# A change to a kernel

A Trainium2 kernel in raw Bass. Each change is traced through the code before it is run; then its result is given, and at the end why.

## The inputs

From the reference program:

~~~python
D_MODEL = 1024
BATCH = 1
SEQ = 512
DEPTH = 1
HEAD_DIM = 64
D_MIX = D_MODEL
A_HEADS = D_MIX // 2 // HEAD_DIM
A_KV = A_HEADS // 4
B_HEADS = D_MIX // 2 // HEAD_DIM
B_KV = B_HEADS // 4
D_A = A_HEADS * HEAD_DIM
D_B = B_HEADS * HEAD_DIM
KV_A = A_KV * HEAD_DIM
KV_B = B_KV * HEAD_DIM
N_HEADS_TOTAL = A_HEADS + B_HEADS
SWA_WINDOW = 128
ATTN_BLOCK = 128
CMP_LEN = 32
CMP_STRIDE = 16
CMP_HIDDEN = 256
SEL_LEN = 64
SEL_TOPK = 16
NSA_WINDOW = 512
NSA_Q_CHUNK = 32
N_NSA_BRANCHES = 3
N_BUCKETS = 32
MAX_DISTANCE = 128
FORCE_BONUS = 1e4
EPS = 1e-6
PROJ_SIZES = (D_A, KV_A, KV_A, D_A,
              D_B, KV_B, KV_B, KV_B, KV_B, KV_B, KV_B, D_B, B_HEADS * N_NSA_BRANCHES)
D_PROJ = sum(PROJ_SIZES)
DEPTH_2 = 2
GRID_W = 64
CTX_LEN = 256
N_MIXERS = 4
NORM_EPS = 1e-6
ROPE_THETA = 10000.0
BLOCK = 128
NEG_INF = -1e30
DIFF_HEADS = D_MODEL // (2 * HEAD_DIM)
DIFF_V_DIM = 2 * HEAD_DIM
DIFF_QK_WIDTH = 2 * DIFF_HEADS * HEAD_DIM
DIFF_V_WIDTH = DIFF_HEADS * DIFF_V_DIM
def setup_inputs(seed=0):
    out = dict(first_inputs(seed))
    for name, value in second_inputs(seed + 1).items():
        if name != "x":
            out[name + "_2"] = value
    return out
def setup_inputs(seed=0):
    import zlib
    import numpy as np
    out = dict(_drawn_inputs(seed))
    spreads = {}
    factors = {'b_ada': 8.0,
     'norm_gain': 5.069,
     'b_nsa_gate': 8.0,
     'q_gain_a': 8.0,
     'k_gain_a': 8.0,
     'sinks': 30.008,
     'q_gain_b': 8.0,
     'k_gain_cmp': 8.0,
     'k_gain_sel': 8.0,
     'k_gain_win': 8.0,
     'cmp_pos_k': 8.0,
     'w_cmp_k1': 4.762,
     'w_cmp_k2': 4.931,
     'rel_bias': 3.548,
     'diff_q_norm_2': 8.0,
     'diff_k_norm_2': 8.0,
     'diff_lam_q1_2': 64.0,
     'diff_lam_k1_2': 64.0,
     'diff_lam_q2_2': 8.0,
     'diff_lam_k2_2': 8.0,
     'diff_subln_2': 30.443,
     'norm2_2': 8.0}
    for name, (base, spread) in spreads.items():
        noise = np.random.default_rng([zlib.crc32(name.encode()), seed]).standard_normal(out[name].shape)
        drawn = base * np.exp(spread * noise) if base else spread * noise
        out[name] = jnp.asarray(drawn.astype(out[name].dtype))
    for name, factor in factors.items():
        out[name] = (out[name] * factor).astype(out[name].dtype)
    return out
~~~

## The kernel

This version passes the check below. Parts that the changes do not touch are left out, as marked.

~~~python
from contextlib import ExitStack
import numpy as np
import concourse.bass as bass
from concourse import mybir
F32 = mybir.dt.float32
F32R = mybir.dt.float32r
ALU = mybir.AluOpType
ACT = mybir.ActivationFunctionType
AX = mybir.AxisListType
P = 128
D = 1024
S = 512
CTX = 256
KEYS = S + CTX
KT = D // P
QT = S // P
# ... lines 17 to 20 left out
NCP = 32
# ... lines 22 to 32 left out
C_ID, C_BLK, C_ONE, C_ROT, C_MASK, C_HOT, C_HEAD, C_COS, C_SIN = 0, 128, 256, 384, 512, 768, 1408, 1424, 1680
C_KEEP = 768
C_ALL = 1936
STAGES = [
# ... lines 37 to 43 left out
    ("gate", 1, 1, 1, 0, 0),
    ("kvq", 1, 6, 6, 6, 5),
    ("att", 1, 12, 0, 42, 6),
    ("w_out2", 1, 4, 0, 0, 0),
    ("norm_b", 1, 0, 0, 1, 0),
    ("diff", 1, 24, 0, 0, 0),
    ("wo1", 1, 4, 0, 0, 0),
    ("wo2", 1, 4, 0, 0, 0),
    ("ada5", 1, 0, 0, 2, 0),
    ("norm_d", 1, 0, 0, 1, 0),
    ("up0", FT, 2, 2, 0, 0),
    ("ada6", 1, 0, 0, 4, 0),
    ("down0", 4, 6, 2, 0, 0),
    ("ada7a", 1, 0, 0, 1, 0),
    ("norm_e", 1, 0, 0, 1, 0),
    ("ada7b", 1, 0, 0, 1, 0),
    ("conv_in", 4, 6, 6, 0, 0),
    ("conv_out", 4, 2, 2, 0, 0),
    ("ada7c", 1, 0, 0, 1, 0),
# ... lines 63 to 69 stand in the diff
    g = t = u = n = 0
    out = {}
    for name, it, pg, pt, pu, pn in STAGES:
        out[name] = (g, t, u, n, pg, pt, pu, pn)
        g, t, u, n = g + it * pg, t + it * pt, u + it * pu, n + it * pn
    out["end"] = (g, t, u, n, 0, 0, 0, 0)
    return out
START = starts()
P_Z, P_DIFF, P_UP = START["z"][0], START["diff"][0], START["up0"][0]
SIDE_SLOT = 4
AHEAD = [START[name][0] for name in ("up0", "conv_in", "up1")]
def slot(p):
    for base in AHEAD:
        if base <= p < base + 2:
            return 9 + p - base
    if p == P_Z:
        return SIDE_SLOT
    if P_Z < p < P_DIFF:
        return (p - 1) % 2
# ... lines 89 to 158 left out
ATT = [(j, qt, g, 0) for j in range(4) for qt in range(QT) for g in range(2)]
N_A = len(ATT)
ATT += [(4 + j, qt, g, x) for j in range(4) for qt in range(QT) for x in (1, 2) for g in range(2)]
# ... lines 162 to 188 left out
class At:
    def __init__(self, stage, i=0):
        self.g0, self.t0, self.u0, self.n0, self.pg, self.pt, self.pu, self.pn = START[stage]
        self.i, self.stage = i, stage
    def first(self):
        return self.stage in AFTER_NORM and self.i == 0
    def panel(self, j):
        return self.g0 + j + self.pg * self.i
    def tile_round(self, t):
        return (self.t0 + t) // 2 + (self.pt // 2) * self.i
    def small(self, u):
        return self.u0 + u + self.pu * self.i
    def norm(self, n):
        return self.n0 + n + self.pn * self.i
def wait(eng, sem, value):
    if isinstance(value, int) and value <= 0:
        return
    eng.wait_ge(sem, value)
def hybrid_then_diff_conv(nc, ins, consts, dist_rows, dist_table, out):
    with ExitStack() as ctx:
        def sb(name, shape, dt=F32, stack=ctx):
            return stack.enter_context(nc.sbuf_tensor(name, shape, dt))
        def sem(name):
            return ctx.enter_context(nc.semaphore(name))
        H = sb("H", [P, KT, S])
        WS = sb("WS", [P, 2, 8, P])
        WH = sb("WH", [P, 2, 8, P], F32R)
        WL = sb("WL", [P, 2, 8, P], F32R)
        CN = sb("CN", [P, C_KEEP])
# ... lines 218 to 238 left out
        IDENT, BLK, ONES, ROT = (CN[:, c:c + P] for c in (C_ID, C_BLK, C_ONE, C_ROT))
        one = ExitStack()
        with ExitStack() as start_up:
            AB = sb("AB", [P, KT, 2 * D], F32, start_up)
            XS = sb("XS", [P, QT, D], F32, start_up)
# ... lines 244 to 253 left out
        ON = sb("ON", [P, QT, P], F32, one)
        OC = sb("OC", [P, QT, 2, HD], F32, one)
        GT = sb("GT", [P, QT, NGATE], F32, one)
# ... lines 257 to 272 left out
        VP = sb("VP", [P, 3, QT, P], F32, one)
# ... lines 274 to 323 left out
        OUT = sb("OUT", [P, QT, D], F32, five)
        five.close()
        G_QA, G_QB, G_DQ, G_SUB, G_LAM = range(5)
        PS = ctx.enter_context(nc.psum_tensor("PS", [P, 8, S], F32))
# ... lines 328 to 338 left out
        tile_done = sem("tile_done")
        acc_free = [sem(f"acc_free{b}") for b in range(2)]
# ... lines 341 to 356 left out
        gate_exp, gate_add, gate_out = sem("gate_exp"), sem("gate_add"), sem("gate_out")
        gate_turned, gate_in = sem("gate_turned"), sem("gate_in")
        cz_zero, zero_col, fill_free = (sem(n) for n in ("cz_zero", "zero_col", "fill_free"))
        qk_done, z_max, p_exp, pt_done, pt_out, pv_done, o_weight, o_first, o_out = (sem(n) for n in (
            "qk_done", "z_max", "p_exp", "pt_done", "pt_out", "pv_done", "o_weight", "o_first", "o_out"))
        c_keep = sem("c_keep")
        out_done, out_res = sem("out_done"), sem("out_res")
        table_a, table_b = sem("table_a"), [sem(f"table_b{i}") for i in range(2)]
        c_step, c_exp, c_out = sem("c_step"), sem("c_exp"), sem("c_out")
        y_hi, y_lo = sem("y_hi"), sem("y_lo")
        ctx_sq, ctx_ln, ctx_rs, ctx_out, ctx_scale, ctx_t, ctx_hi, ctx_lo = (sem(n) for n in (
            "ctx_sq", "ctx_ln", "ctx_rs", "ctx_out", "ctx_scale", "ctx_t", "ctx_hi", "ctx_lo"))
        tables, t_done, t_square, t_sum, t_ln, t_root, t_mul, t_rope, t_out, v_taken = (sem(n) for n in (
            "tables", "t_done", "t_square", "t_sum", "t_ln", "t_root", "t_mul", "t_rope", "t_out", "v_taken"))
        x_done, x_free = sem("x_done"), sem("x_free")
        d_half, d_qk, d_max, d_exp, d_rec, d_coef, d_out, d_pt, d_pto, d_pv = (sem(n) for n in (
            "d_half", "d_qk", "d_max", "d_exp", "d_rec", "d_coef", "d_out", "d_pt", "d_pto", "d_pv"))
        o_square, o_small, o_ln, o_root, o_scale, o_taken = (sem(n) for n in (
            "o_square", "o_small", "o_ln", "o_root", "o_scale", "o_taken"))
# ... lines 376 to 382 stand in the diff
            n = [it for name, it, *_ in STAGES if name == stage][0]
            for i in range(n):
                yield At(stage, i), not (stage == last_weights and i == n - 1)
        def one(tensor, i, f=1, o=0):
            if isinstance(i, int):
                return tensor[:, f * i + o, :]
            return tensor[:, bass.ds(f * i + o, 1), :].rearrange("p o c -> p (o c)")
        def view(t, *dims):
            return bass.AP(t.tensor, t.offset, [t.ap[0]] + [list(d) for d in dims])
        def weights(p):
            s = slot(p)
            if s == SIDE_SLOT:
                return MH.rearrange("p k (h c) -> p (k h) c", h=2), ML.rearrange("p k (h c) -> p (k h) c", h=2)
            if s >= 9:
                return NH[:, s - 9, :, :], NL[:, s - 9, :, :]
            if s >= 7:
                return QH[:, s - 7, :, :], QL[:, s - 7, :, :]
            return (WH[:, s, :, :], WL[:, s, :, :]) if s < 2 else (XH[:, s - 2, :, :], XL[:, s - 2, :, :])
        def head_at(act_in, hd):
# ... lines 402 to 408 left out
        def tile_ready(eng, n):
            if last_of_block(n):
                eng.wait_ge(w_used, used_by(P_DIFF + 2 * block_of(n) + 1))
            else:
                eng.wait_ge(t_done, sum(not last_of_block(m) for m in range(n + 1)))
        def tile_taken(eng, n):
            if TILES[n][1] == "V":
                eng.wait_ge(v_taken, n + 1 - turned_before(n))
            else:
                eng.wait_ge(t_mul, 2 * (turned_before(n) + 1))
        def tile_turned(eng, n):
            eng.wait_ge(x_done, TURNS.index(("T", n)) + 1)
# ... lines 421 to 424 left out
        def loads_of(p):
            n = 0
            for q in range(p % 2, p + 1, 2):
                four = P_DIFF <= q < P_DIFF + 24 and KINDS[(q - P_DIFF) // 6][(q - P_DIFF) // 2 % 3] != "V"
                kvq, att = At("kvq").g0, At("att").g0
                two = (0 <= q - At("z").g0 < 8 or 2 <= q - kvq < 6 or q - att in (0, 5, 6, 7, 8, 9, 10, 11)
                       or 0 <= q - At("w_out2").g0 < 4)
                n += 64 if four else 32 if two else 16
            return n
        def columns(w, c, n=P):
            c = slice(c, c + n) if isinstance(c, int) else bass.ds(c, n)
            return w.rearrange("(k p) n -> p k n", p=P)[:, :, c]
        def acc(a, t):
            return (a.t0 + t) % 2
        def bank_of(a, t):
            if a.first() and a.stage != "kcvc" and t < 2:
                return 2 + t
            return (a.t0 + t) % 2
        def wait_accs(eng, stage):
# ... lines 444 to 469 stand in the diff
            def twice(a):
                return bass.AP(a.tensor, a.offset, [[HD, 1], [0, 2], [1, HD]])
            rows = [(V_C, rows_of(ins["c"][0])), (V_C2, rows_of(ins["c_2"][0])), (V_CC, rows_of(ins["c_ctx_2"])),
                    (V_BADA, rows_of(ins["b_ada"][0])), (V_NG, rows_of(ins["norm_gain"][0])),
                    (V_N1, ins["norm1_2"].rearrange("l (r c) -> (l r) c", c=P)),
                    (V_N2, ins["norm2_2"].rearrange("l (r c) -> (l r) c", c=P)),
                    (V_CONV, ins["sc_conv_w_2"][0].rearrange("j (r c) -> (j r) c", c=P)),
                    (V_SUB, ins["diff_subln_2"]),
                    (V_ADAB, ins["ada_b_2"].rearrange("l (r c) -> (l r) c", c=P)),
                    (V_POSK, ins["cmp_pos_k"][0].rearrange("(m two) d -> m (two d)", two=2)),
                    (V_POSV, ins["cmp_pos_v"][0].rearrange("(m two) d -> m (two d)", two=2))]
            rows += [(V_LAM + j, ins[n]) for j, n in enumerate(
                ("diff_lam_q1_2", "diff_lam_k1_2", "diff_lam_q2_2", "diff_lam_k2_2"))]
            rows += [(v, twice(ins[n])) for v, n in (
                (V_QA, "q_gain_a"), (V_KA, "k_gain_a"), (V_QB, "q_gain_b"), (V_KCMP, "k_gain_cmp"),
                (V_KSEL, "k_gain_sel"), (V_KWIN, "k_gain_win"), (V_DQ, "diff_q_norm_2"), (V_DK, "diff_k_norm_2"))]
            return rows
        def rows_in(eng, share):
            for v, src in small_rows()[share::2]:
# ... lines 489 to 493 left out
                eng.dma_start(dst, src).then_inc(vec_in, 16)
        @block.sync
        def _(sp):
            sp.dma_start(CN[:, :], consts[:, 0:C_KEEP]).then_inc(const_in, 16)
            sp.wait_ge(vec_zero, 1)
            rows_in(sp, 0)
            sp.dma_start(HOT[:, :], consts[0:34, C_HOT:C_HOT + 640]).then_inc(row_in, 16)
            sp.dma_start(RB[0:32, :], ins["rel_bias"]).then_inc(row_in, 16)
            sp.dma_start(RB[32:34, :], consts[32:34, C_HEAD:C_HEAD + 16]).then_inc(row_in, 16)
            w_ada = ins["w_ada"][0].rearrange("(k p) n -> k p n", p=P)
            for k in range(KT):
                sp.dma_start(AB[:, k, :], w_ada[k, :, 0:2 * D]).then_inc(ada_loaded[k], 16)
            def panel(a, j, src, kts=8, cols=P):
                s = a.panel(j) % 2
                wait(sp, w_lo, 2 * (a.panel(j) - 1))
                sp.dma_start(WS[:, s, 0:kts, 0:cols], src).then_inc(w_loaded[s], 16)
# ... lines 510 to 513 left out
            for half in range(2):
                sp.dma_start(W2[:, 0, :, half * HD:(half + 1) * HD],
                             ins["w_cmp_k2"][0].rearrange("(c p) d -> p c d", p=P)).then_inc(w2_in, 16)
            sp.dma_start(W2[:, 1, :, 0:HD], ins["w_cmp_v2"][0].rearrange("(c p) d -> p c d", p=P)).then_inc(w2_in, 16)
            def hidden_in(q):
                w = ins[("w_cmp_k1", "w_cmp_v1")[q // 4]][0][4 * P * (q % 4):4 * P * (q % 4 + 1), :]
                wait(sp, m_lo, q)
                sp.dma_start(MW[:, :, :], w.rearrange("(k p) n -> p k n", p=P)).then_inc(m_loaded, 16)
            def head_pair(a, j, c):
                p = a.panel(j)
                wait(sp, w_lo, 2 * (p - 1))
                w = w_in.rearrange("(k p) n -> p k n", p=P)
                for g in range(2):
                    sp.dma_start(WS[:, p % 2, :, g * HD:(g + 1) * HD], w[:, :, c + 256 * g:c + 256 * g + HD])\
# ... lines 528 to 552 left out
            for half in range(2):
                for c in range(4):
                    p = At("att").panel(8 + c) if half == 0 else At("w_out2").panel(c)
                    wait(sp, w_lo, 2 * (p - 1))
                    stage = WS[:, p % 2, :, :].rearrange("p a b -> p (a b)").rearrange("p (k c) -> p k c", k=4)
                    for g in range(2):
                        sp.dma_start(stage[g * HD:(g + 1) * HD, :, :], w[half, g, :, :, 2 * P * c:2 * P * (c + 1)])\
                            .then_inc(w_loaded[p % 2], 16)
            w = ins["diff_w_qkv_2"][0].rearrange("(k p) n -> p k n", p=P)
            def staged(p, *parts):
                wait(sp, w_lo, 2 * (p - 1))
                stage = WS[:, p % 2, :, :].rearrange("p a b -> p (a b)").rearrange("p (k c) -> p k c", k=4)
                for c, n, src in parts:
                    sp.dma_start(stage[:, :, c:c + n], src).then_inc(w_loaded[p % 2], 16)
            for g in range(GROUPS):
                for kind, name in enumerate(KINDS[g]):
                    base = {"K": D, "V": 2 * D, "Q": 0}[name]
                    for half in range(2):
                        k = slice(4 * half, 4 * half + 4)
# ... lines 572 to 580 left out
                    staged(At("wo1").g0 + 4 * half + c, (0, 2 * P, w[:, 4 * half:4 * half + 4, 2 * P * c:2 * P * (c + 1)]))
            def ffn(l):
                w = ins["ffn_w_gate_up_2"][l]
                for a, _ in passes(sp, f"up{l}"):
                    panel(a, 0, columns(w, a.i * P))
                    panel(a, 1, columns(w, a.i * P + FF))
                w = ins["ffn_w_down_2"][l]
                for a, _ in passes(sp, f"down{l}"):
                    for j in range(2):
                        for k, kts in enumerate((8, 8, 6)):
                            panel(a, 3 * j + k, columns(w[k * D:k * D + kts * P, :], a.i * (2 * P) + j * P), kts)
            ffn(0)
            w = ins["sc_w_in_2"][0]
            for a, _ in passes(sp, "conv_in"):
                for j in range(2):
                    panel(a, 3 * j, columns(w, a.i * (2 * P) + (D + j * P)))
                    panel(a, 3 * j + 1, columns(w, a.i * (2 * P) + (2 * D + j * P)))
                    panel(a, 3 * j + 2, columns(w, (a.i + a.i + j) * P))
            for a, _ in passes(sp, "conv_out"):
# ... lines 600 to 606 stand in the diff
            pool.memset(EPSC[:, :], EPS).then_inc(eps_set, 1)
            pool.wait_ge(cs_ready, 1)
            pool.wait_ge(small_free, At("ada_a").small(0) + 1)
            pool.wait_ge(rows_out, 16)
            pool.memset(VCP[:, :, :], 0.0).then_inc(cz_zero, 1)
            pool.memset(KCN[:, :, :], 0.0).then_inc(cz_zero, 1)
            def load_part(i):
                n, k = divmod(i, KT)
                name, layer, q, _ = PARTS[n]
                if i >= A_SLOTS:
                    pool.wait_ge(part_sum, sums_done(i - A_SLOTS))
                w = ins[name][layer].rearrange("(k p) n -> k p n", p=P)
                pool.dma_start(AW[:, i % A_SLOTS, :], w[k, :, q * D:(q + 1) * D]).then_inc(part_in[i % A_SLOTS], 16)
            pool.wait_ge(w_lo, 2 * (At("z").panel(1) + 1))
            for i in range(A_SLOTS):
# ... lines 622 to 627 stand in the diff
            def take_panel(a, j):
                pe.wait_ge(w_lo, 2 * (a.panel(j) + 1))
                return slot(a.panel(j))
            def take_acc(a, t):
                b = (a.t0 + t) % 2
                second = a.stage in ("up0", "up1") and a.i == 1 or a.stage == "conv_in" and a.i == 0 and 2 <= t < 4
                wait(pe, acc_free[b], a.tile_round(t) - (1 if second else 0))
                return bank_of(a, t)
            def small_bank(a):
                return PS[:, SIDE if a.stage == "att" else SMALL, :]
            def take_small(a, u):
                wait(pe, small_free, a.small(u))
                return small_bank(a)
            def product(out_ap, s, act_hi, act_lo, ks, k0, start, stop, base=None):
                for k in ks:
                    if base is not None:
                        pe.wait_ge(f_lo, base + k0 + k + 1)
                    mm(out_ap, WL[:, s, k, :], act_hi(k0 + k), start=start and k == ks[0], stop=False)
                    mm(out_ap, WH[:, s, k, :], act_lo(k0 + k), start=False, stop=False)
# ... lines 647 to 650 left out
            def linear(a, j, t, hi, lo, ready=None, base=0):
                b = take_acc(a, t)
# ... lines 653 to 662 left out
            def linear_pair(a, hi, lo, base):
                for t in range(2):
                    take_panel(a, t)
                tiles = [(weights(a.panel(t)), take_acc(a, t)) for t in range(2)]
# ... lines 667 to 674 left out
            def turn_in(a, t, src, n):
                b = take_acc(a, t)
                for tt in range(n):
                    m = tp(PS[:, b, tt * P:(tt + 1) * P], src[:, tt, t * P:(t + 1) * P], IDENT)
                m.then_inc(tile_done, 1)
# ... lines 680 to 696 left out
            def square_sum(stage, count, beside=0):
                a = At(stage)
# ... lines 699 to 709 left out
            for k in range(2):
                take_small(a, k)
                tp(PS[:, SMALL, 0:P], VEC[:, k, :], IDENT).then_inc(small_done, 1)
# ... lines 713 to 724 left out
            for f in range(KT):
                turn_in(At("x_in"), f, XS, QT)
# ... lines 727 to 751 left out
            def turn_hidden():
                pe.wait_ge(hid_act, 2)
                for kv in range(2):
                    for ch in range(2):
                        c = (2 * kv + ch) * 2 * NC
                        m = tp(PS[:, 5, c:c + 2 * NC], HS[:, kv, ch * P:(ch + 1) * P], IDENT[0:2 * NC, 0:2 * NC])
# ... lines 758 to 778 left out
            s, b = take_panel(a, 0), take_acc(a, 0)
# ... lines 780 to 785 left out
            def turn_values(a, u):
                bank = take_small(a, u)
                for t in range(QT):
                    m = tp(bank[:, t * P:(t + 1) * P], VZ[:, t * P:(t + 1) * P], IDENT)
# ... lines 790 to 793 left out
            pe.wait_ge(acc_free[acc(At("gate"), 0)], At("gate").tile_round(0) + 1)
            for t in range(QT):
                m = tp(PS[:, 4, t * NGATE:(t + 1) * NGATE], GF[:, t * P:(t + 1) * P], IDENT[0:NGATE, 0:NGATE])
# ... lines 797 to 802 left out
            pe.wait_ge(acc_free[acc(a, 1)], a.tile_round(1) + 1)
# ... lines 804 to 815 left out
            def rows(g):
                return slice(g * HD, (g + 1) * HD)
# ... lines 818 to 828 left out
            def turn(v):
# ... lines 830 to 832 left out
                for j in range((k1 - k0) // P):
                    m = tp(PS[:, ROW + v % ROWS, j * P:(j + 1) * P], ZP[:, v % 4, j * P:(j + 1) * P], IDENT)
# ... lines 835 to 853 left out
            def turn_pair(pp):
                pe.wait_ge(o_out, pp + 1 if pp < 4 else 4 + 4 * (pp - 3))
                bank = take_small(att, att_small(f"y{pp}"))
                for qt in range(QT):
                    m = tp(bank[:, qt * P:(qt + 1) * P], ON[:, qt, :], IDENT)
                m.then_inc(small_done, 1)
            def compressed_logits(j):
                pe.wait_ge(nrm_out, att.norm(fill_norm(FILLS.index(("Q", j)))) + 1)
                bank = take_small(att, att_small(f"l{j}"))
                for g in range(2):
                    for qt in range(QT):
                        c = (g * QT + qt) * NCP
# ... lines 866 to 871 left out
            def compressed_turn(j, g):
                pe.wait_ge(c_exp, j + 1)
                bank = take_small(att, att_small(f"t{j}{g}"))
                for qt in range(QT):
                    m = tp(bank[0:NCP, qt * P:(qt + 1) * P], CE[:, g * QT + qt, :], IDENT)
                m.then_inc(small_done, 1)
            def compressed_weigh(j):
                bank = take_small(att, att_small(f"w{j}"))
                for qt in range(QT):
# ... lines 881 to 915 left out
            def turn_context(q):
                pe.wait_ge(ctx_out, 2)
                bank = take_small(att, att_small(f"c{q}"))
                for t in range(2):
                    for tt, x in enumerate((RAW, RS)):
                        flat, f = x[:, :, :].rearrange("p a n -> p (a n)"), 2 * q + t
                        m = tp(bank[:, t * CTX + tt * P:t * CTX + (tt + 1) * P], flat[:, f * P:(f + 1) * P], IDENT)
# ... lines 923 to 937 left out
            def mix_rows(bank, p, t, ks):
                wh, wl = weights(p)
                c = slice(P * (t % 2), P * (t % 2) + P)
# ... lines 941 to 998 left out
            def fill(n):
# ... lines 1000 to 1014 left out
                for half in range(2):
                    th, tl = (CAH, CAL) if a == 2 else (A2H, A2L)
                    tok = slice((2 * (a % 2) + half) * P, (2 * (a % 2) + half + 1) * P)
# ... lines 1018 to 1030 left out
            def turn(what):
# ... lines 1032 to 1041 left out
                for j in range(4):
# ... lines 1043 to 1047 left out
                    m = tp(PS[:, 1, j * P:(j + 1) * P], src, IDENT)
# ... lines 1049 to 1051 left out
            def diff_logits(u):
# ... lines 1053 to 1061 left out
                for m, k0, k1 in ((1, 0, CTX), (0, 0, S), (1, CTX, KEYS), (0, S, KEYS)):
                    c, h = 2 * S + m * KEYS, slice(m * HD, (m + 1) * HD)
# ... lines 1064 to 1070 left out
            def diff_turn(u):
# ... lines 1072 to 1074 left out
                for j in range(KEYS // P):
                    x = tp(FLAT[:, 5 * S + j * P:5 * S + (j + 1) * P], E[:, 0, j * P:(j + 1) * P], IDENT)
# ... lines 1077 to 1088 left out
            def out_tile(t, half, ks, bank):
# ... lines 1090 to 1092 left out
                for k in ks:
                    pe.wait_ge(y_lo, 8 + k + 1)
                    c = slice(P * (t % 2), P * (t % 2) + P)
# ... lines 1096 to 1131 left out
                        pe.wait_ge(d_exp, 2 * UNITS_D)
                        out_tile(0, 1, range(4, 7), WO2_BANK[0])
                    if u % 4 == 0:
                        turn(("O", u // 4 - 1))
                    diff_weigh(u)
            for t in range(1, WO2_AHEAD):
                if t == 3:
                    pe.wait_ge(wo_res, 8)
                out_tile(t, 1, range(4, 7), WO2_BANK[t])
                if t == 2:
                    turn(("O", 7))
            for t in range(WO2_AHEAD):
                out_tile(t, 1, range(7, 8), WO2_BANK[t])
            for t in range(WO2_AHEAD, 8):
                if t == 6:
                    pe.wait_ge(x_free, len(TURNS))
                if t == 7:
                    pe.wait_ge(wo_res, 9)
                out_tile(t, 1, range(4, 8), WO2_BANK[t])
# ... lines 1151 to 1156 stand in the diff
                    if a.first():
                        linear_pair(a, A3H, A3L, base)
                    else:
                        linear(a, 0, 0, A3H, A3L)
                        linear(a, 1, 1, A3H, A3L)
                    if l == 0 and a.i in TAKES:
                        add_part(At("ada6"), TAKES.index(a.i), 6 + TAKES.index(a.i))
                for a, _ in passes(pe, f"down{l}"):
                    for t in range(2):
                        b = take_acc(a, t)
                        for k, kts in enumerate((8, 8, 6)):
                            p = a.panel(3 * t + k)
                            for h in range(2):
                                pe.wait_ge(w_lo, 2 * p + 1 + h)
                                m = product(PS[:, b, :], slot(p), tiles_of(GH), tiles_of(GL), range(4 * h, min(kts, 4 * h + 4)),
# ... lines 1172 to 1177 stand in the diff
            add_beside(At("ada7b"), 0, 11, 5)
            for a, _ in passes(pe, "conv_in"):
                if a.first():
                    linear_pair(a, A4H, A4L, 32)
                for j in range(2 if a.first() else 0, 6):
                    linear(a, j, j, A4H, A4L)
            for a, _ in passes(pe, "conv_out"):
                for t in range(2):
# ... lines 1186 to 1192 stand in the diff
            def split(a, j, more=True):
                if not more:
                    return
                split_panel(a.panel(j))
            def split_panel(p):
                act.wait_ge(w_loaded[p % 2], loads_of(p))
                if previous(p) is None and P_DIFF <= p < P_UP:
                    act.wait_ge(y_lo, 8)
                elif previous(p) is not None:
                    act.wait_ge(w_used, used_by(previous(p)))
                if p - AHEAD[0] in (0, 1):
                    act.wait_ge(d_pv, UNITS_D)
                if p - AHEAD[1] in (0, 1):
                    act.wait_ge(w_used, At("down0", 3).panel(3) + 1)
                for half in range(2):
                    k = slice(4 * half, 4 * half + 4)
                    f(weights(p)[0][:, k, :], WS[:, p % 2, k, :], ACT.Copy).then_inc(w_hi, 1)
            def panel_done(a, j):
                act.wait_ge(w_used, a.panel(j) + 1)
            def squares(a, t, count, src):
                act.wait_ge(acc_free[acc(a, t)], a.tile_round(t) + 1)
                act.wait_ge(ss_add, count - 2)
                f(SQ[:, t % 2, :], src, ACT.Square).then_inc(h_sq, 1)
            def root(a, u, out_ap, scale, done, cols):
                act.wait_ge(small_done, a.small(u) + 1)
                f(LT[:, 0:cols], PS[:, SIDE if a.stage == "att" else SMALL, 0:cols], ACT.Ln, bias=EPSC[:, 0:1], scale=scale).then_inc(small_free, 1)
                act.wait_ge(small_free, a.small(u) + 1)
                f(out_ap, LT[:, 0:cols], ACT.Exp, scale=-0.5).then_inc(done, 1)
# ... lines 1221 to 1229 left out
            def wait_norm(eng, a, n):
                if a.n0 + n >= 2:
                    eng.wait_ge(nrm_out, a.norm(n) - 1)
            def layer_norm(stage, L, dst, tok, bias, n=S, first_panels=None, tiles=range(KT)):
                if 0 in tiles:
                    root(At(stage), 0, RS[:, 0, 0:n], 1.0 / D, ln_rs, n)
# ... lines 1236 to 1256 left out
            for k in range(KT):
                b = acc(a, k)
                act.wait_ge(tile_done, k + 1)
# ... lines 1260 to 1262 left out
                f(H[:, k, :], PS[:, b, :], ACT.Copy).then_inc(acc_free[b], 1)
# ... lines 1264 to 1272 left out
            layer_norm("norm_a", 0, A1H, slice(0, S), M1, first_panels=At("kcvc"))
# ... lines 1274 to 1288 left out
            for kv in range(2):
                act.wait_ge(acc_free[acc(a, kv)], a.tile_round(kv) + 1)
                for g in range(2):
                    h = slice(g * HD, (g + 1) * HD)
# ... lines 1293 to 1296 left out
            for t in range(8):
# ... lines 1298 to 1304 left out
                f(Y[:, t, :], PS[:, acc(a, t), :], ACT.Silu).then_inc(acc_free[acc(a, t)], 1)
# ... lines 1306 to 1310 left out
            def place_values(a, u, x):
                act.wait_ge(small_done, a.small(u) + 1)
                bank = SIDE if a.stage == "att" else SMALL
                f(VP[:, x, :, :].rearrange("p t c -> p (t c)"), PS[:, bank, :], ACT.Copy).then_inc(small_free, 1)
            def stage_values(a, t):
                panel_done(a, t)
                f(VZ[:, :], PS[:, acc(a, t), :], ACT.Copy).then_inc(acc_free[acc(a, t)], 1)
# ... lines 1318 to 1325 left out
            head_square(a, 0, PS[:, acc(a, 0), :])
# ... lines 1327 to 1337 left out
            for j in range(4):
# ... lines 1339 to 1353 left out
                head_square(a, 1 + j, PS[:, acc(a, 2 + j), :])
# ... lines 1355 to 1456 left out
            def residual_square(t):
                act.wait_ge(out_res, t + 1)
                wait(act, ss_add, 6 + t)
                f(SQ[:, t % 2, :], H[:, t, :], ACT.Square).then_inc(h_sq, 1)
            def residual_tile(a, t, per, r, more=True, squared=True):
                for p in range(per):
                    split(a, per * t + p + 1, more or t == 0 or p < per - 1)
                if squared:
                    squares(a, t, 2 * a.i + (8 * r + t), one(H, a.i, 2, t))
            def residual(stage, r, squared=True):
                for a, more in passes(act, stage):
# ... lines 1468 to 1587 left out
            for t in range(8):
                act.wait_ge(wo_res, 8 + t + 1)
                act.wait_ge(ss_add, 14 + t)
                f(SQ[:, t % 2, :], H[:, t, :], ACT.Square).then_inc(h_sq, 1)
            def ffn(l, stage, L, shift, r, squared):
                split(At(f"up{l}"), 1)
                split(At(f"up{l}"), 2)
                layer_norm(stage, L, A3H, slice(0, S), M2[:, shift:shift + 8])
                load_set(SILU)
                for a, more in passes(act, f"up{l}"):
# ... lines 1598 to 1600 left out
                    act.wait_ge(acc_free[acc(a, 1)], a.tile_round(1))
                    f(SQ[:, 0, :], PS[:, bank_of(a, 0), :], ACT.Silu).then_inc(acc_free[acc(a, 0)], 1)
                    split(a, 2, more and not a.first())
                    act.wait_ge(acc_free[acc(a, 1)], a.tile_round(1) + 1)
# ... lines 1605 to 1611 left out
            layer_norm("norm_e", 4, A4H, slice(0, S), M2[:, 48:56])
            for a, _ in passes(act, "conv_in"):
                for j in range(2):
# ... lines 1615 to 1617 left out
                    f(SQ[:, j, :], PS[:, bank_of(a, 3 * j), :], ACT.Copy).then_inc(acc_free[acc(a, 3 * j)], 1)
# ... lines 1619 to 1621 left out
                    act.wait_ge(acc_free[acc(a, 3 * j + 2)], a.tile_round(3 * j + 2) + 1)
# ... lines 1623 to 1626 left out
        def _(dve):
            tt, ts, stt, copy = dve.tensor_tensor, dve.tensor_scalar, dve.scalar_tensor_tensor, dve.tensor_copy
# ... lines 1629 to 1632 left out
            def split_panel(p):
                hi, lo = weights(p)
                for half in range(2):
                    k = slice(4 * half, 4 * half + 4)
# ... lines 1637 to 1647 left out
            def add_pieces(first, end):
                for i in range(first, end):
# ... lines 1650 to 1667 left out
            def take_part(a, u, v, dst, at, read):
# ... lines 1669 to 1671 left out
                bank = PS[:, SIDE if a.stage == "att" else SMALL, :]
                tt(cut(dst, at, 4), bank[:, 0:4], cut(VT, v, 4), ALU.add).then_inc(read, 1)
                tt(cut(dst, at + 4, 4), bank[:, 4:8], cut(VT, v + 4, 4), ALU.add).then_inc(small_free, 1)
            def add_ada():
                both = AA[:, :, :].rearrange("p a n -> p (a n)")
                for k in range(KT):
# ... lines 1678 to 1681 left out
                    else:
                        dve.wait_ge(ada_used, 2 * k - 1)
                        for half in range(2):
                            c = slice(D * half, D * (half + 1))
# ... lines 1686 to 1704 left out
            def take_raw(a, n, src, gain, done, cols=S):
# ... lines 1706 to 1708 left out
                ts(RAW[:, (a.n0 + n) % 2, 0:cols], src, gain, None, ALU.mult).then_inc(done, 1)
            def norm(a, n, dst, done=None, cols=S):
                dve.wait_ge(rs_ready, a.norm(n) + 1)
                if done is not None:
                    dve.wait_ge(*done)
# ... lines 1714 to 1716 left out
            for k in range(2):
                dve.wait_ge(small_done, a.small(k) + 1)
                copy(VT[:, k * P:(k + 1) * P], PS[:, SMALL, 0:P]).then_inc(small_free, 1)
            for k in range(2):
                dve.wait_ge(small_done, a.small(2 + k) + 1)
                copy(US[:, k * 320:(k + 1) * 320], PS[0:16, SMALL, 0:320]).then_inc(small_free, 1)
# ... lines 1723 to 1735 left out
            layer_norm(0, 0, H, A1H, A1L, slice(0, S), M1[:, 8:16], M1[:, 0:8], V_NG, 0)
            a = At("kcvc")
            split(a, 2)
            for kv in range(2):
                panel_done(a, kv)
                copy(KCR[:, kv, :], PS[:, acc(a, kv), :]).then_inc(acc_free[acc(a, kv)], 1)
# ... lines 1742 to 1771 left out
            copy(GF[:, :], PS[0:NGATE, acc(a, 0), :]).then_inc(acc_free[acc(a, 0)], 1)
# ... lines 1773 to 1775 left out
            def head_raw(a, n, t, gain):
                b = acc(a, t)
                take_raw(a, n, PS[:, b, :], gain, acc_free[b])
            def head_norm(a, n, t, dst):
                norm(a, n, dst, (acc_free[acc(a, t)], a.tile_round(t) + 1))
# ... lines 1781 to 1787 left out
            tt(GT[:, :, :], PS[:, 4, 0:QT * NGATE].rearrange("p (t n) -> p t n", t=QT),
               GBB[:, :].rearrange("p (o n) -> p o n", o=1).to_broadcast([P, QT, NGATE]), ALU.add).then_inc(gate_in, 1)
# ... lines 1790 to 1799 left out
            copy(view(TBA[:, 0, 2 * P:], [2 * P + 1, 8], [1, 1]), view(SINK[:, :], [1, 8], [1, 1])).then_inc(gains, 1)
            head_raw(a, 1, 2, qa)
            for j in range(1, 4):
                split(a, 3 + j)
                add_pieces(12 + j, 13 + j)
                if j == 2:
# ... lines 1806 to 1809 left out
                    copy(VCP[0:NC, :, :].rearrange("n g d -> n (g d)"), PS[0:NC, 2, 0:2 * HD]).then_inc(vc_in, 1)
# ... lines 1811 to 1890 left out
            def compressed_weights(j):
# ... lines 1892 to 1899 left out
                by = view(GT[:, 0, 3 * j:], [12, 2], [NGATE, QT])
                tt(SC[:, 40:48].rearrange("p (h q) -> p h q", h=2), SC[:, 32:40].rearrange("p (h q) -> p h q", h=2),
                   by, ALU.mult).then_inc(c_step, 1)
            def compressed_kept(j):
                dve.wait_ge(c_step, 7 * j + 7)
                dve.wait_ge(small_done, att.small(ATT_SMALLS.index(f"w{j}")) + 1)
                for g in range(2):
                    m = tt(OC[:, :, g, :], view(PS[:, SIDE, HD * g:], [P, QT], [1, HD]),
                           view(SC[:, 40 + 4 * g:], [1, QT], [0, HD]), ALU.mult)
# ... lines 1909 to 1960 left out
            def first_residual(t):
# ... lines 1962 to 1965 left out
                stt(H[:, t, :], PS[:, 0, :], M1[:, 16 + t:17 + t], H[:, t, :], ALU.mult, ALU.add).then_inc(fill_free, 1)
# ... lines 1967 to 1989 left out
                i = (v - 6) // 4
                if v % 4 == 2 and 0 <= i < 8 and FILLS[i][0] != "V":
                    fill_normed(i)
                if v % 4 == 1 and v < N_A:
                    split(att, v // 4 + 1)
                if 4 <= v <= 32 and v % 4 == 0:
                    add_pieces(16 + (v - 4) // 4, 17 + (v - 4) // 4)
                if 38 <= v <= 66 and v % 4 == 2:
                    add_pieces(24 + (v - 38) // 4, 25 + (v - 38) // 4)
                if v in (36, 56, 70, 84):
                    split(att, 9 + (36, 56, 70, 84).index(v))
                if v in SPLIT_AT:
                    split_tile(SPLIT_AT.index(v))
                if v > OUT_AT and (v - OUT_AT) % 7 == OUT_STEPS[-1] + 1:
                    first_residual((v - OUT_AT) // 7)
                if v < N_A and v % 4 == 3 and FILLS[v // 4][0] != "V":
                    fill_raw(v // 4)
            group_weights(15)
            group_mixed(15)
# ... lines 2009 to 2017 stand in the diff
                stt(h, PS[:, b, :], by, h, ALU.mult, ALU.add).then_inc(acc_free[b], 1)
                if squared:
                    add_squares(t, 2 * a.i + (8 * r + t))
            def residual(stage, r, gate, squared=True):
# ... lines 2022 to 2027 stand in the diff
                if bank is None:
                    take_part(At(stage), u, V_ADAB + 8 * (n - 1), M2, 8 * (n - 1), part_read)
                    return
                dve.wait_ge(small_done, At(stage).small(u) + 1)
                c = 8 * (n - 1)
                tt(M2[:, c:c + 8], PS[:, bank, 0:8], VT[:, V_ADAB + c:V_ADAB + c + 8], ALU.add).then_inc(part_read, 1)
                dve.wait_ge(part_read, n + 1)
                dve.memset(MARK[:, 0:1], 0.0).then_inc(small_free, 1)
            def rope_tables():
                dve.wait_ge(rope_in, 32)
                ts(GD[:, 0, :], GD[:, 0, :], 0.125, None, ALU.mult).then_inc(tables, 1)
                dve.wait_ge(tables, 1)
                for which in range(2):
                    for half in range(2):
                        for part in range(2):
                            gain = GD[:, which, 32 * (half if part == 0 else 1 - half):]
                            tt(view(ROPE[:, which, part, HD * half:], [P, 2], [32, 2], [1, 32]),
                               view(ANGLE[:, part, HD * half:], [P, 2], [32, 2], [1, 32]),
                               view(gain, [0, 2], [0, 2], [1, 32]), ALU.mult).then_inc(tables, 1)
            clear_squares(2)
            def second_residual(t):
# ... lines 2049 to 2052 left out
                stt(H[:, t, :], PS[:, (0, 6, 2, 3, 4, 5, 0, 6)[t], :], M1[:, 16 + t:17 + t], H[:, t, :], ALU.mult, ALU.add)\
# ... lines 2054 to 2077 left out
            def norm_half(h):
                layer_norm(1 + h, None if h else 1, H, A2H, A2L, slice(CTX * h, CTX * (h + 1)), M2[:, 8:16], M2[:, 0:8],
# ... lines 2080 to 2156 left out
            def out_residual(t, half, bank):
# ... lines 2158 to 2163 left out
                stt(H[:, t, :], PS[:, bank, :], M2[:, 16 + t:17 + t], H[:, t, :], ALU.mult, ALU.add).then_inc(wo_res, 1)
# ... lines 2165 to 2228 left out
            def ffn(l, L, part, gain, r, squared):
                split(At(f"up{l}"), 1)
                split(At(f"up{l}"), 2)
                layer_norm(L, L - 1, H, A3H, A3L, slice(0, S), M2[:, 8 * part + 8:8 * part + 16], M2[:, 8 * part:8 * part + 8], gain, 0)
                for a, more in passes(dve, f"up{l}"):
                    b0, b1 = acc(a, 0), acc(a, 1)
# ... lines 2235 to 2238 left out
                    dve.wait_ge(acc_free[b0], a.tile_round(0) + 1)
                    tt(RAW[:, 0, :], SQ[:, 0, :], PS[:, bank_of(a, 1), :], ALU.mult).then_inc(acc_free[b1], 1)
# ... lines 2241 to 2253 left out
            layer_norm(4, 3, H, A4H, A4L, slice(0, S), M2[:, 56:64], M2[:, 48:56], V_N1 + 8, 0)
            take_layer_part("ada7b", 0, 11, 5)
            dve.memset(CU[:, :, :], 0.0).then_inc(cu_zero, 1)
            dve.wait_ge(cu_zero, 1)
            for a, _ in passes(dve, "conv_in"):
                for j in range(2):
                    bc, bu, bb = (acc(a, 3 * j + x) for x in range(3))
# ... lines 2261 to 2263 left out
                    panel_done(a, 3 * j + 1)
                    dve.wait_ge(acc_free[bc], a.tile_round(3 * j) + 1)
                    tt(CU[:, j, 1:S + 1], PS[:, bank_of(a, 3 * j + 1), :], SQ[:, j, :], ALU.mult).then_inc(acc_free[bu], 1)
                    dve.wait_ge(acc_free[bu], a.tile_round(3 * j + 1) + 1)
                    for tap in range(3):
                        wt = VT[:, bass.ds(2 * a.i + (V_CONV + 8 * tap + j), 1)]
                        if tap == 0:
                            ts(CV[:, j, :], CU[:, j, 0:S], wt, None, ALU.mult).then_inc(c_tap, 1)
                        else:
                            stt(CV[:, j, :], CU[:, j, tap:tap + S], wt, CV[:, j, :], ALU.mult, ALU.add).then_inc(c_tap, 1)
                        dve.wait_ge(c_tap, 6 * a.i + (3 * j + tap + 1))
                    split(a, 3 * j + 3)
                    panel_done(a, 3 * j + 2)
                    tt(YT[:, j, :], PS[:, bank_of(a, 3 * j + 2), :], CV[:, j, :], ALU.mult).then_inc(acc_free[bb], 1)
                    dve.wait_ge(y_hi, 16 + 2 * a.i + j + 1)
                    tt(YL[:, 2 * a.i + j, :], YT[:, j, :], YH[:, 2 * a.i + j, :].bitcast(F32), ALU.subtract).then_inc(y_lo, 1)
                    if (a.i, j) in CONV_PIECES:
                        add_pieces(conv_pieces_by(a.i, j), conv_pieces_by(a.i, j) + CONV_PIECES[a.i, j])
            clear_squares(5)
# ... lines 2283 to 2289 stand in the diff
    c[:, C_BLK:C_BLK + P] = np.arange(P)[:, None] // HD == np.arange(P)[None, :] // HD
    c[:, C_ONE:C_ONE + P] = 1.0
    for m in range(P):
        c[m + 16 if m // 16 % 2 == 0 else m - 16, C_ROT + m] = -1.0 if m // 16 % 2 == 0 else 1.0
    t = np.arange(QT)[None, :, None] * P + np.arange(P)[:, None, None]
    end = np.arange(NCP)[None, None, :] * 16 + 31
    mask = np.where((end <= t) & (np.arange(NCP) < NC), 0.0, NEG).reshape(P, QT * NCP)
    c[:, C_MASK:C_MASK + 2 * QT * NCP] = np.tile(mask, (1, 2))
    dist = S - 1 - np.arange(640)
    n = np.maximum(dist, 0)
    far = 16 + (np.log(np.maximum(n, 1).astype(np.float32) / np.float32(16)) / np.float32(np.log(8.0))
                * np.float32(16)).astype(np.int32)
    bucket = np.where(n < 16, n, np.minimum(far, 31))
    c[bucket, C_HOT + np.arange(640)] = 1.0
    c[32, C_HOT:C_HOT + 640] = np.where(dist >= P, NEG, 0.0)
    c[33, C_HOT:C_HOT + 640] = np.where(dist < 0, NEG, 0.0)
    c[32, C_HEAD:C_HEAD + 8] = 1.0
    c[33, C_HEAD:C_HEAD + 16] = 1.0
    freq = np.float32(10000.0) ** (-np.arange(16, dtype=np.float32) / np.float32(16))
    pos = np.arange(S)
    row, col = (pos // 64).astype(np.float32), (pos % 64).astype(np.float32)
    for tile in range(QT):
# ... lines 2312 to 2342 left out
~~~

## The check

Each version is built for the chip and then run in the instruction-level simulator with its race detector on. The run must end, and the outputs must be finite and agree with the reference within bounds. A version can fail by a data race, a semaphore race, a deadlock, NaN or inf, wrong values, a read of memory that it has not written, or a refusal by the build. The simulator fills memory that was never written with NaN and refuses most reads of bytes that still belong to an earlier tile.

## Change 1, to the kernel above

~~~diff
--- before.py
+++ after.py
@@ -63,7 +63,7 @@
     ("norm_f", 1, 0, 0, 1, 0),
     ("up1", FT, 2, 2, 0, 0),
     ("down1", 4, 6, 2, 0, 0),
-    ("out", 1, 0, 8, 0, 0),
+    ("out", 1, 0, 0, 0, 0),
 ]
 AFTER_NORM = ("kcvc", "up0", "conv_in", "up1")
 def starts():
@@ -376,7 +376,7 @@
         wo_done, wo_res = sem("wo_done"), sem("wo_res")
         lam_mul, lam_out = sem("lam_mul"), sem("lam_out")
         f_hi, f_lo = sem("f_hi"), sem("f_lo")
-        c_tap, cu_zero, out_sent = sem("c_tap"), sem("cu_zero"), sem("out_sent")
+        c_tap, cu_zero, out_kept, out_sent = sem("c_tap"), sem("cu_zero"), sem("out_kept"), sem("out_sent")
         block = ctx.enter_context(nc.Block())
         last_weights = [s[0] for s in STAGES if s[2]][-1]
         def passes(eng, stage):
@@ -444,26 +444,10 @@
             a = At(stage)
             for t in range(2):
                 eng.wait_ge(acc_free[(a.t0 + t) % 2], a.tile_round(t))
-        def send(sp):
-            wait_accs(sp, "end")
-            sp.dma_start(out[0].rearrange("(t p) d -> p t d", p=P), OUT[:, :, :]).then_inc(out_sent, 16)
-            sp.wait_ge(out_sent, 16)
-        def turn_out(pe, take_acc):
-            a = At("out")
-            take_acc(a, 0)
-            take_acc(a, 1)
-            for f in range(KT):
-                b = take_acc(a, f)
-                for t in range(QT):
-                    m = pe.transpose(PS[:, b, t * P:(t + 1) * P], H[:, f, t * P:(t + 1) * P], IDENT)
-                m.then_inc(tile_done, 1)
-        def take_out(dve):
-            a = At("out")
-            for k in range(KT):
-                b = (a.t0 + k) % 2
-                dve.wait_ge(tile_done, 8 + k + 1)
-                dve.tensor_copy(OUT[:, :, k * P:(k + 1) * P], PS[:, b, :].rearrange("p (t c) -> p t c", t=QT))\
-                    .then_inc(acc_free[b], 1)
+        def send_tile(eng, f):
+            eng.wait_ge(out_kept, f + 1)
+            c = slice(f * P, (f + 1) * P)
+            eng.dma_start(out[0].rearrange("(t p) d -> p t d", p=P)[:, :, c], OUT[:, :, c]).then_inc(out_sent, 16)
         def small_rows():
             def rows_of(a):
                 return a.rearrange("(r c) -> r c", c=P)
@@ -600,7 +584,8 @@
                 for j in range(2):
                     panel(a, j, columns(ins["sc_w_out_2"][0], a.i * (2 * P) + j * P))
             ffn(1)
-            send(sp)
+            send_tile(sp, KT - 1)
+            sp.wait_ge(out_sent, 16 * KT)
         @block.gpsimd
         def _(pool):
             pool.memset(VEC[:, :, :], 0.0).then_inc(vec_zero, 1)
@@ -622,6 +607,8 @@
                 load_part(i)
             for i in range(A_SLOTS, KT * len(PARTS)):
                 load_part(i)
+            for f in range(KT - 1):
+                send_tile(pool, f)
         @block.tensor
         def _(pe):
             mm, tp = pe.matmul, pe.transpose
@@ -1151,6 +1138,14 @@
             for x in range(2):
                 pe.wait_ge(wo_res, 8 + WO2_BANK.index(SUM_BANKS[x]) + 1)
                 add_beside(At("ada5"), x, 4 + x, SUM_BANKS[x])
+            def turn_out(f):
+                a = At("down1", f // 2)
+                pe.wait_ge(acc_free[acc(a, f % 2)], a.tile_round(f % 2) + 1)
+                if f >= 4:
+                    pe.wait_ge(out_kept, f - 3)
+                for t in range(QT):
+                    m = tp(PS[:, 2 + f % 4, t * P:(t + 1) * P], H[:, f, t * P:(t + 1) * P], IDENT)
+                m.then_inc(tile_done, 1)
             def ffn(l, count, base):
                 square_sum("norm_d" if l == 0 else "norm_f", count, 2 if l == 0 else 1)
                 for a, _ in passes(pe, f"up{l}"):
@@ -1172,6 +1167,11 @@
                                             8 * k, k == 0 and h == 0, k == 2 and h == 1,
                                             FT * l if a.i == 0 and t == 0 else None)
                             m.then_inc(w_used, 1)
+                            if l == 1 and a.i == 3 and t == 1 and k == 0:
+                                turn_out(6)
+                        if l == 1 and a.i and t == 0:
+                            turn_out(2 * a.i - 2)
+                            turn_out(2 * a.i - 1)
             ffn(0, 24, 24)
             add_beside(At("ada7a"), 0, 10, SUM_BANKS[1])
             square_sum("norm_e", 32, 1)
@@ -1186,7 +1186,7 @@
                     linear(a, t, t, YH, YL, y_lo if a.i == 0 and t == 0 else None, 16)
             add_beside(At("ada7c"), 0, 12, SUM_BANKS[1])
             ffn(1, 40, 40)
-            turn_out(pe, take_acc)
+            turn_out(7)
         @block.scalar
         def _(act):
             f = act.activation
@@ -2009,9 +2009,14 @@
             take_pair(7)
             split(At("w_out2"), 1)
             split_tile(7)
+            def take_out(f):
+                dve.wait_ge(tile_done, KT + f + 1)
+                copy(OUT[:, :, f * P:(f + 1) * P], PS[:, 2 + f % 4, :].rearrange("p (t c) -> p t c", t=QT)).then_inc(out_kept, 1)
             def residual_tile(a, t, per, r, gate, more=True, squared=True):
                 for p in range(per):
                     split(a, per * t + p + 1, more or t == 0 or p < per - 1)
+                if a.stage == "down1" and a.i == 3 and t == 1:
+                    take_out(6)
                 panel_done(a, per * t + per - 1)
                 b, h = acc(a, t), one(H, a.i, 2, t)
                 by = gate[:, 2 * a.i + t:2 * a.i + t + 1] if isinstance(a.i, int) else gate[:, bass.ds(2 * a.i + t, 1)]
@@ -2022,6 +2027,9 @@
                 for a, more in passes(dve, stage):
                     for t in range(2):
                         residual_tile(a, t, a.pg // 2, r, gate, more, squared)
+                        if stage == "down1" and a.i and t == 0:
+                            take_out(2 * a.i - 2)
+                            take_out(2 * a.i - 1)
                     if stage == "down0":
                         add_pieces(92 + a.i, 93 + a.i)
             def take_layer_part(stage, u, n, bank=None):
@@ -2283,7 +2291,7 @@
             residual("conv_out", 4, M2[:, 64:72])
             take_layer_part("ada7c", 0, 12, SUM_BANKS[1])
             ffn(1, 5, 9, V_N2 + 8, 5, False)
-            take_out(dve)
+            take_out(7)
 def constants():
     c = np.zeros((P, C_ALL), np.float32)
     c[:, C_ID:C_ID + P] = np.eye(P)
~~~

### Trace

1. The diff, in order.
 - `STAGES`: "out" goes from 8 tiles to 0, so only `START["end"]` moves.
 - Semaphores: `out_kept` is new.
 - `send`, `turn_out` and `take_out` (banks 0 and 1, `acc_free`, one DMA) go; `send_tile` comes, one 128-column block of `OUT` per DMA.
 - SP: sends block 7 and waits for `out_sent` at 128. Pool: sends blocks 0 to 6.
 - PE: `turn_out(f)` writes bank `2 + f % 4`, waits on `acc_free` and `out_kept`, increments `tile_done`; called inside `down1` and once at the end.
 - DVE: `take_out(f)` copies that bank to `OUT`, increments `out_kept`; called inside `residual`, `residual_tile` and at the end.

2. Does the stage table shift a live count? "out" and "end" follow `down1`. `last_weights` picks stages with nonzero `s[2]`, still `down1`. The printed users of "out" and "end" are the removed functions. All earlier starts are unchanged.

3. Is H tile f final when PE reads it? `turn_out(f)` waits `acc_free[acc(a, f % 2)]` at `a.tile_round(f % 2) + 1`, with a = `At("down1", f // 2)`. DVE's `stt(h, PS[:, b, :], by, h, ...)` writes `one(H, a.i, 2, t)`, which is H tile 2i+t, and then increments that same `acc_free`. For f=0 this is pass 0, t=0; f=5 is pass 2, t=1; f=7 is pass 3, t=1. Each tile increments its bank's semaphore once, so round r+1 means tile r is taken. `squared` is False for this call, and no printed later line writes H. The read is ordered by the increment on the writing instruction.

4. The order of calls on PE. Pass 0: none. Pass 1, after t=0: 0, 1. Pass 2: 2, 3. Pass 3 after t=0: 4, 5. In pass 3, t=1, after the k=0 body: 6. After `ffn(1)`: 7. The `if` for 6 stands at the level of `m.then_inc(w_used, 1)`, outside the h loop, so it runs once.
 DVE: pass 1 after residual t=0: 0, 1; pass 2: 2, 3; pass 3: 4, 5; then 6 inside `residual_tile(3, t=1)` before `panel_done`; 7 after `ffn`. The orders match.
 `tile_done` was 8 after `x_in`, as the removed `wait_ge(tile_done, 8 + k + 1)` also assumed. `take_out(0)` waits 9, `take_out(5)` waits 14 and `take_out(7)` waits 16. The counts line up.

5. Reuse of banks 2 to 5 among the new turns. f=0..3 use 2, 3, 4, 5; f=4 returns to bank 2 and waits `out_kept` 1, the copy of tile 0. f=6 waits 3, the copy of tile 2 from bank 4. f=7 waits 4, the copy of tile 3 from bank 5. While DVE reads one bank, PE writes another. No bank conflict among them.

6. Do older users of banks 2 to 5 still run? `up1` pass 0 uses banks 2 and 3 through `bank_of`. ACT reads bank 2 and increments `acc_free`; DVE reads bank 3 and increments the other. The much later `acc_free` rounds required by `turn_out(0)` include both. The ada7c sum uses `SUM_BANKS[1]`, whose value is left out; DVE reads it in `take_layer_part` before `ffn(1)`, waits `part_read`, and then increments `small_free`. Bank 5 of ada7b was read before `conv_in`. If `SMALL` were among 2 to 5, its last reader is norm_f's root, on which all of `up1` depends through the normalised activations. These all close before `down1`.

7. Does a transpose amid an accumulation harm it? `turn_out(6)` runs after k=0 of pass 3, t=1, with bank 0 or 1 half accumulated. The Trainium skill's PSUM page says the written-bits are cleared over the bank of the output only. The turn is in bank 4, so the open sum keeps its bits. Four turns in one bank never accumulate. Operands are fp32 H, fp32 `IDENT` and fp32 PSUM, as in `turn_in`.

8. Can the three engines lock? Pass 1: PE finishes t=0 products (panels 0 to 2), then `turn_out(0)` and `turn_out(1)` need only pass 0 residuals. DVE has done those before entering `residual_tile(1, 0)`, since their inputs are complete and their splits reach panel 6. DVE then splits panels 1, 2, 3, takes t=0, and waits for turns 0 and 1, which PE issues without needing anything further from DVE.
 PE's t=1 needs panel 3, already split in the t=0 tile; panels 4 and 5 are split after the copies. This closes.
 Pass 3: DVE splits panels 4 and 5, then waits for turn 6. The split of 5 needs panel 3 used; PE increments `w_used` for panel 3 before calling `turn_out(6)`. Turn 6 waits for the residual of (3, t=0), done before, and `out_kept` 3, reached in pass 2. PE then uses panels 4 and 5, already split, and DVE's `panel_done(a, 5)` is met.
 Turn 7 waits for residual (3, t=1), which comes after copy 6. No cycle.

9. Do `w_used` or ACT's schedule change? The new turns increment only `tile_done`. `split` on ACT waits `w_used` and `w_loaded` and never `out_kept`. Nothing shifts.

10. The sends. `send_tile(eng, f)` waits `out_kept` f+1 before reading block f of `OUT`; the increment sits on the copy. Pool sends 0..6 after its last `load_part`; SP sends 7. Eight DMAs add 16 each, and SP waits for 128, the total. The Trainium skill's DMA page warns about intermediate values with several DMAs on one semaphore; only the full total is waited for, so every transfer has landed. Destinations are disjoint 128-column blocks in 512-byte runs, no cast, three dims, legal on both queues. The blocks 0..7 cover all 1024 columns.

11. Names. `take_out` is defined in the DVE body before `residual`, and its `copy` is bound at the top. `turn_out` uses `tp`. `send_tile` is in the outer body beside `out`, `OUT`, `out_kept`. One more semaphore is added; the total is not shown in full, and 256 exist.

12. Does `OUT` now live beside something still in use? It is 4·1024·4 = 16384 bytes per partition, from stack `five`, which closes at once. Formerly it was written only after all of `down1`; now `take_out(0)` writes in pass 1, while PE still reads `GH`, `GL` and weight slots and DVE and ACT write weights. The allocations of `GH` and `GL` and the opening of `five` are left out, so overlap cannot be decided. Buffers dead before `down1`, such as the conv ones, are ordered through PE's turn. The printed WS, WH, WL and H come from `ctx`, which stays open, so they cannot overlap. This point remains open; no printed line shows a clash.

13. Weighing. Counts, banks, H ordering, send totals and progress all close. The riskiest new access is turn 4 overwriting bank 2, closed by `pe.wait_ge(out_kept, f - 3)`. The residual risk is the earlier life of `OUT`, which would appear as a data race with `GH` or `GL` reads if the memory were shared. The forecast is a pass.

Verdict before the run: it passes the check (chance of passing: 75 in 100).

### Result

The version failed with a semaphore race.

~~~text
SemaphoreRace: SP (I-632) increments semaphore 247:out_sent from 112 to 128 and is not ordered after Pool (I-16970)'s wait for it >= 112, which can be met by Pool (I-850) (incremented it to 16), Pool (I-852) (incremented it to 32), Pool (I-854) (incremented it to 48), Pool (I-856) (incremented it to 64), Pool (I-858) (incremented it to 80), Pool (I-860) (incremented it to 96), Pool (I-862) (incremented it to 112) and also by Pool (I-852) (incremented it to 32), Pool (I-854) (incremented it to 48), Pool (I-856) (incremented it to 64), Pool (I-858) (incremented it to 80), Pool (I-860) (incremented it to 96), Pool (I-862) (incremented it to 112) and this update: on hardware the wait may pass after either.
~~~

## Trying a fix

SP's update, I-632, raises `out_sent` from 112 to 128 and is not ordered after Pool's wait I-16970 for 112. Pool sends seven blocks, 7 · 16 = 112; SP sends block 7 by `send_tile(sp, KT - 1)`. No printed Pool line waits on `out_sent`, so I-16970 is likely a closing wait for Pool's own transfers. SP starts after `out_kept` 8, which orders nothing after those transfers' completion: SP's 16 with six of Pool's could make 112. The change set this off by letting two queues share `out_sent`. For this race, SP's increment can be ordered after the seven that Pool's wait counts. A wait for 112 on SP before its send does so, keeps both senders and needs no further semaphore; a second semaphore would press on a total already at number 247.

~~~diff
--- before.py
+++ after.py
@@ -585,4 +585,5 @@
                     panel(a, j, columns(ins["sc_w_out_2"][0], a.i * (2 * P) + j * P))
             ffn(1)
+            sp.wait_ge(out_sent, 16 * (KT - 1))
             send_tile(sp, KT - 1)
             sp.wait_ge(out_sent, 16 * KT)
~~~

Only Pool's seven transfers can bring `out_sent` to 112 before SP issues its own, so SP's increment comes after every increment that Pool's wait counts, and SP's final wait for 128 is unchanged. Pool's sends need nothing from SP beyond weight loads already issued, so no cycle is added. The remaining risk is a fault reported only after this one, such as in the values of `OUT` or its memory; the late position of the race makes that less likely. Chance of passing: 89 in 100.

The patched version stopped with an error in the simulator.

~~~text
RuntimeError: Attempt to update semaphore #247 out_sent but it's being used by a software dma
~~~

### A second try, on top of the first

The first try's cause held, but its patch fell short: the race is no longer reported, and the run now stops at the update itself. The new message says that semaphore 247, `out_sent`, is updated while a software DMA uses it. Pool's seven `send_tile(pool, f)` transfers are software DMAs by the Trainium skill's DMA page; the eighth, `send_tile(sp, KT - 1)`, is a hardware-queue DMA from SP. Ordering it after 112 does not alter who updates the semaphore. The fault is the mixed use, set off by SP's send line. A repair must leave `out_sent` to one kind of DMA. Pool sending all eight blocks does this without a further semaphore; the per-block sends stay, and SP only waits, for 8 · 16 = 128.

~~~diff
--- before.py
+++ after.py
@@ -585,6 +585,4 @@
                     panel(a, j, columns(ins["sc_w_out_2"][0], a.i * (2 * P) + j * P))
             ffn(1)
-            sp.wait_ge(out_sent, 16 * (KT - 1))
-            send_tile(sp, KT - 1)
             sp.wait_ge(out_sent, 16 * KT)
         @block.gpsimd
@@ -609,5 +607,5 @@
             for i in range(A_SLOTS, KT * len(PARTS)):
                 load_part(i)
-            for f in range(KT - 1):
+            for f in range(KT):
                 send_tile(pool, f)
         @block.tensor
~~~

All eight increments now come from Pool's software DMAs, so neither SP's update nor a mixed user of `out_sent` remains. A closing wait on Pool should count 128, as SP's does, and no increment is left outside either. Pool's last send waits for `out_kept` 8, which DVE reaches in `take_out(7)` without needing Pool's sends, so no cycle forms. The remaining risk is a hidden fault in the values or in the memory of `OUT`. Chance of passing: 90 in 100.

The patched version passed the check.

The pass confirms that `out_sent` works with Pool as its one updater; the patched version was not run on a chip. The patch cures the fault and gives up SP as sender of block 7. The closing wait is a guess in both tries. The first try's "a total already at number 247" reads a number as a total: 247 names the semaphore, and 256 exist. Its run stopped with an error, so it did not show the race gone.

## Why change 1 failed

An increment that a wait for at least a count did not count, but that could stand in for one that it counted, is safe only when it is ordered after the wait or after the increments that the wait counted. This comes from the checker's race rule. The first try's run shows a second rule of the simulator: it refused SP's hardware-queue update of a semaphore in use by Pool's software DMAs, although SP had first waited for all seven of their increments. The removed `send` had a single DMA, from SP, on `out_sent`, which kept both rules.

SP's wait for the full total was sound. On a chip Pool's wait could pass early, but SP still held until all blocks had landed, so harm is unlikely. What follows Pool's wait is not printed, and no chip run shows it.

The trace in hindsight. Step 10 went wrong. It cited the warning about a shared semaphore and closed it with "only the full total is waited for". That holds for SP's printed wait and assumed that no other wait on `out_sent` existed. It also called the transfers "legal on both queues", which looks at each DMA alone and not at a software and a hardware queue updating one semaphore. Step 13 repeats this: it lists the send totals as closed and places the remaining risk in the life of `OUT`.

That Pool is made to wait for its share is seen only in the message, and the ban on mixed use only in the first try's run. Yet the two unordered producers on two kinds of queue were in plain view.

Step 12 left the overlap of `OUT` with `GH` and `GL` open. The patched version keeps the early copies, and no race was reported there. The counts in steps 4, 5 and 8 recount correctly.

To carry over. When a change splits DMAs between Pool's software queue and a hardware queue, give each kind its own completion semaphore or let one engine issue them all. Where two engines' DMAs on hardware queues share a semaphore, order each increment that a wait does not count after that wait or after the increments that it counts. Check every partial count that one engine might wait for, including a wait the builder may add for that engine's DMAs, and whether software and hardware DMAs update the same semaphore. For a software and a hardware DMA on one semaphore, ordering the two is not enough.
